# A change to a kernel

A Trainium2 kernel in raw Bass. Each change is traced through the code before it is run; then its result is given, and at the end why.

## The inputs

From the reference program:

~~~python
D_MODEL = 1024
BATCH = 1
SEQ = 256
DEPTH = 2
PL_DIM = 256
N_EVEN = (DEPTH + 1) // 2
N_ODD = DEPTH // 2
CONV_A_WIDTH = D_MODEL
CONV_A_KERNEL = 3
GDN_HEADS = 8
GDN_HEAD_DIM = 128
GDN_WIDTH = GDN_HEADS * GDN_HEAD_DIM
GDN_CONV_KERNEL = 4
GDN_CHUNK = 64
HGRN_HEAD_DIM = 128
HGRN_WIDTH = 2 * D_MODEL
HGRN_HEADS = HGRN_WIDTH // HGRN_HEAD_DIM
HGRN_CHUNK = 32
EVEN_IN = 4 * CONV_A_WIDTH + 4 * GDN_WIDTH + 2 * GDN_HEADS
EVEN_MIX = CONV_A_WIDTH + GDN_WIDTH
ODD_IN = 4 * HGRN_WIDTH
ODD_MIX = HGRN_WIDTH
DEEPNORM_ALPHA = (2.0 * DEPTH) ** 0.25
DEEPNORM_BETA = (8.0 * DEPTH) ** -0.25
NORM_EPS = 1e-5
N_MIXERS = 2
N_CONV_LAYERS = (DEPTH + 1) // 2
N_ATTN_LAYERS = DEPTH // 2
N_HEADS = 16
HEAD_DIM = D_MODEL // N_HEADS
MOBA_BLOCK = 256
MOBA_TOP_K = 3
Q_CHUNK = 64
CONV_WIDTH = 31
D_FF = 4 * D_MODEL
N_MOD = 6
EPS = 1e-6
_drawn_inputs = setup_inputs
def setup_inputs(seed=0):
    out = dict(first_inputs(seed))
    for name, value in second_inputs(seed + 1).items():
        if name != "x":
            out[name + "_2"] = value
    return out
def setup_inputs(seed=0):
    import zlib
    import numpy as np
    out = dict(_drawn_inputs(seed))
    spreads = {}
    factors = {'a_log': 2.769,
     'gdn_norm_g': 8.0,
     'lower_bounds': 8.0,
     'hgrn_norm_g': 8.0,
     'conv_b_in_2': 8.0,
     'conv_dw_b_2': 8.0,
     'conv_ln_g_2': 3.021,
     'conv_ln_b_2': 8.0,
     'conv_b_out_2': 8.0,
     'attn_q_norm_g_2': 8.0,
     'attn_k_norm_g_2': 8.0}
    for name, (base, spread) in spreads.items():
        noise = np.random.default_rng([zlib.crc32(name.encode()), seed]).standard_normal(out[name].shape)
        drawn = base * np.exp(spread * noise) if base else spread * noise
        out[name] = __import__('jax').numpy.asarray(drawn.astype(out[name].dtype))
    for name, factor in factors.items():
        out[name] = (out[name] * factor).astype(out[name].dtype)
    return out
~~~

## The kernel

This version passes the check below. Parts that the changes do not touch are left out, as marked.

~~~python
import numpy as np
import concourse.bass as bass
from concourse import mybir
from contextlib import ExitStack
T = 256
NR, NS = 3, 3
BW = 16448
ALPHA = 4.0 ** 0.25
NEG = -1.0e30
COLS = [("conv_a_w", 24), ("conv_b_w", 96), ("gdn_g", 1), ("lb", 32), ("hgrn_g", 1), ("ln_g", 16), ("ln_b", 16),
        ("ada_b", 96), ("mix_g", 16), ("mlp_g", 16), ("b_in", 16), ("dw", 248), ("dw_b", 8),
        ("cln_g", 8), ("cln_b", 8), ("b_out", 8), ("qn_g", 1), ("kn_g", 1), ("wbg", 128)]
# ... lines 13 to 25 left out
def constants():
# ... lines 27 to 36 left out
    put("gm", np.concatenate(lv, 1).astype(np.float32))
    k = np.arange(256)[None, :]
    d0 = np.where(j >= i, -(j - i).astype(np.float32), np.float32(NEG))
    d1 = np.where(j + 128 >= k, -(j + 128 - k).astype(np.float32), np.float32(NEG))
    late = np.concatenate([i // 64 == j // 64, d0, d1], 1).astype(np.float32)
# ... lines 42 to 47 stand in the diff
class Signal:
    def __init__(self, name, sem, on=None):
        self.name, self.sem, self.on, self.n = name, sem, on, 0
    def tick(self, *point, on=None, by=1):
        self.n += by
        AT[self.name, point] = self.n
        if on or self.on:
            LATEST[on or self.on] = (self.sem, self.n)
        return self.sem
# ... lines 57 to 65 left out
    def tick(self, *point, on):
        LATEST[on] = self(*point)
        return self.sem
# ... lines 69 to 72 left out
        self.pe, self.ac, self.ve, self.gp = (Signal(name + e, new(name + e), e[1:]) for e in ("_pe", "_ac", "_ve", "_gp"))
class Names:
    pass
def schedule():
    units, slots, where, bank, ada_after = [], [], {}, {}, {}
    turn = [0, 3]
    def add(key, spec, banks=1, end=None):
        if spec is not None:
            where[key] = len(slots)
            slots.append((len(units), end or (key, 1)))
            units.append(spec)
        if banks:
            bank[key] = turn[0] % turn[1]
            turn[0] += 1
# ... lines 87 to 89 left out
    turn[:] = [0, 2]
    fill = []
    for j in range(8):
        fill.append((("a1", j), ("w_in_even", 0, 0, (128 * j, 1024 + 128 * j))))
        fill.append((("a2", j), ("w_in_even", 0, 0, (2048 + 128 * j, 3072 + 128 * j))))
    for n in range(4):
        fill.append((("oa", n), ("w_out_even", 0, 0, 256 * n)))
    for n in range(4):
        fill.append((("zb", n), ("w_in_even", 0, 0, 7168 + 256 * n)))
    for i, (key, spec) in enumerate(fill):
        add(key, spec)
        if 2 <= i < 2 + STREAM_ADA:
            ada_after[where[key]] = (i - 2, len(units))
            units.append(("ada_w", 0, 0, 256 * (i - 2)))
    turn[1] = 3
# ... lines 105 to 124 left out
    def mlp(i):
        for g in range(5):
            if g < 4:
                for n in range(4 * g, 4 * g + 4):
                    add(("w1", i, n), ("mlp_w1", i, 0, 256 * n))
            if g:
# ... lines 131 to 139 stand in the diff
    return units, slots, where, bank, ada_after
def program(nc, xT, wst, wad, cols, rows, crow, pT, cst, late, out, plan):
    f32, fr, i32 = mybir.dt.float32, mybir.dt.float32r, mybir.dt.int32
    ALU, ACT, AX = mybir.AluOpType, mybir.ActivationFunctionType, mybir.AxisListType
    units, slots, where, bank_of, ada_after = schedule()
# ... lines 145 to 148 left out
    ada_unit = {u: n for n, u in ada_after.values()}
    slot_of_unit = {u: p for p, (u, _) in enumerate(slots)}
    ctx = ExitStack()
    with ctx:
# ... lines 153 to 160 left out
        XH = sb("XH", [128, 8, T], fr)
        XL = sb("XL", [128, 8, T], fr)
        YH = sb("YH", [128, 16, T], fr)
        YL = sb("YL", [128, 16, T], fr)
# ... lines 165 to 170 left out
        BIG = sb("BIG", [128, BW])
        RW = sb("RW", [8, 2, T])
        EP = sb("EP", [128, 4])
        PS = [ctx.enter_context(nc.psum_tensor(f"PS{i}", [128, 512], f32)) for i in range(8)]
        S = Names()
        S.raw = [Signal(f"raw{i}", new(f"raw{i}")) for i in range(NR)]
        S.x, S.inp, S.out = Signal("x", new("x")), Signal("inp", new("inp")), Signal("out", new("out"))
        S.p, S.late = [Signal(f"p{i}", new(f"p{i}")) for i in range(2)], Signal("late", new("late"))
        S.ad = [Signal(f"ad{i}", new(f"ad{i}")) for i in range(2)]
        S.mm = Signal("mm", new("mm"), "pe")
        S.hi, S.lo = Signal("hi", new("hi"), "ac"), Signal("lo", new("lo"), "ve")
        S.ah, S.al = Signal("ah", new("ah"), "ac"), Signal("al", new("al"), "ve")
        S.ada = Signal("ada", new("ada"), "ve")
        S.zero = Signal("zero", new("zero"), "gp")
        S.bank = [Bank(f"bank{i}", new(f"bank{i}")) for i in range(8)]
        S.gate, S.qkv, S.ca, S.l2, S.gdn, S.head, S.zb = (Stage(n, new) for n in ("gate", "qkv", "ca", "l2", "gdn", "head", "zb"))
        S.res, S.norm, S.pl, S.hg, S.mod, S.conv, S.mlp, S.att = (
            Stage(n, new) for n in ("res", "norm", "pl", "hg", "mod", "conv", "mlp", "att"))
# ... lines 189 to 194 left out
        def view(off, *shape):
            n = int(np.prod(shape))
            assert off + n <= BW, (off, shape)
            v = BIG[:, off:off + n]
            if len(shape) == 2:
                v = v.rearrange("p (a b) -> p a b", a=shape[0])
            return v
# ... lines 202 to 205 left out
        def two(b):
            return PS[b][:, :].rearrange("p (a b) -> p a b", a=2)
# ... lines 208 to 221 left out
        XHL, YHL, GHL = (XH, XL), (YH, YL), (YH[:, 8:16, :], YL[:, 8:16, :])
# ... lines 223 to 226 left out
        QKV = view(0, 24, T)
# ... lines 228 to 248 left out
        ATT = [view(4096 + 512 * i, 4, 128) for i in range(2)]
# ... lines 250 to 258 left out
        CO = view(7744, 8, T)
        SGC = [view(9792 + 256 * i, 1, T)[:, 0, :] for i in range(2)]
        CO2 = [view(10304 + 256 * i, 1, T)[:, 0, :] for i in range(2)]
        BG = SM[:, 0:8]
        DG = [view(11072 + NP * 128 * i, NP, 128) for i in range(2)]
# ... lines 264 to 273 stand in the diff
        def row(x, h):
            return cs("ident", h, 1, 8).broadcast_to([8, 128])
        def blk(m):
            return slice(m * 128, (m + 1) * 128)
        def tok(c):
            return slice(c * 128, (c + 1) * 128)
        def half(pe, key, hl, k0, n, ready=None):
            p, b = where[key], bank_of[key]
            wh, wl = (w[p % NS][:, :].rearrange("p (k n) -> p k n", k=8) for w in (WH, WL))
            if n == 0:
                pe.wait_ge(*S.lo(p))
                vacate(pe, b, key)
            o = PS[b][:, n * T:(n + 1) * T]
            for k in range(8):
                if ready and n == 0:
                    ready(k)
                h, l = wh[:, k, n * 128:(n + 1) * 128], wl[:, k, n * 128:(n + 1) * 128]
                pe.matmul(o, h, hl[0][:, k0 + k, :], start=(k == 0), stop=False)
                pe.matmul(o, h, hl[1][:, k0 + k, :], start=False, stop=False)
                t = pe.matmul(o, l, hl[0][:, k0 + k, :], start=False, stop=(k == 7))
            t.then_inc(S.mm.tick(key, n), 1)
        def half_tok(pe, key, hl, n, ready=None):
            p, b = where[key], bank_of[key]
            wh, wl = (w[p % NS][:, :].rearrange("p (k n) -> p k n", k=8) for w in (WH, WL))
            if n == 0:
                pe.wait_ge(*S.lo(p))
                vacate(pe, b, key)
            o = PS[b][:, n * T:(n + 1) * T]
            for k in range(8):
                if ready and n == 0:
                    ready(k)
                h, l = (a[:, k, n * 128:(n + 1) * 128] for a in hl)
                pe.matmul(o, h, wh[:, k, :], start=(k == 0), stop=False)
                pe.matmul(o, h, wl[:, k, :], start=False, stop=False)
                t = pe.matmul(o, l, wh[:, k, :], start=False, stop=(k == 7))
            t.then_inc(S.mm.tick(key, n), 1)
        def product(pe, key, hl, k0, ready=None):
            half(pe, key, hl, k0, 0, ready)
            half(pe, key, hl, k0, 1)
        def ramp(pe, keys, hl, k0, ready):
            for key in keys:
                pe.wait_ge(*S.lo(where[key]))
                vacate(pe, bank_of[key], key)
            for k in range(8):
                ready(k)
                for key in keys:
                    b = bank_of[key]
                    wh, wl = (w[where[key] % NS][:, :].rearrange("p (k n) -> p k n", k=8) for w in (WH, WL))
                    for n in range(2):
# ... lines 323 to 327 left out
                        if k == 7:
                            t.then_inc(S.mm.tick(key, n), 1)
        def split_hi(ac, p):
            if p < len(slots):
                u = slots[p][0]
                ac.wait_ge(*S.raw[u % NR](u))
                if p >= NS:
                    ac.wait_ge(*S.mm(*slots[p - NS][1]))
                ac.activation(WH[p % NS][:, :], RAW[u % NR][:, :], ACT.Copy).then_inc(S.hi.tick(p), 1)
# ... lines 337 to 354 left out
        def evicted(key):
            return S.bank[bank_of[key]](key)
        def frees(key):
            return S.bank[bank_of[key]]
        def weave(groups, filler):
            for _ in range(4):
                next(filler, None)
            while groups:
# ... lines 363 to 367 left out
        def sync_program(sp):
# ... lines 369 to 378 left out
            for n in range(4):
                sp.wait_ge(*evicted(("w2", 1, 3, n)))
                sp.dma_start(out[:, 2 * n:2 * n + 2, :], X[:, 2 * n:2 * n + 2, :]).then_inc(S.out.tick(n, by=16), 16)
            sp.wait_ge(*S.out(3))
        def pool_program(gp):
# ... lines 384 to 393 left out
            gp.wait_ge(*S.al("pt", 0))
# ... lines 395 to 404 left out
            for hp in range(2):
                gp.memset(ATT[hp], 0.0).then_inc(S.hg.gp.tick("at", hp), 1)
            for hp in range(8):
# ... lines 408 to 411 left out
                if hp < 6:
                    gp.wait_ge(*S.hg.pe("av", hp))
                    gp.memset(ATT[hp % 2], 0.0).then_inc(S.hg.gp.tick("at", hp + 2), 1)
# ... lines 415 to 436 left out
        def pe_fill(pe):
            for key in FILL:
                for n in range(2):
                    if key[0] == "oa":
                        half(pe, key, YHL, 0, n, (lambda k: pe.wait_ge(*S.al("ya", k // 2))) if key[1] == 0 else None)
# ... lines 442 to 444 left out
        def pe_group(pe, g):
# ... lines 446 to 449 left out
            for w in range(2):
                yield
                sq = view(6144 + 4096 * g + 2048 * w, 4, T)
                pe.wait_ge(*S.l2.ac("sq", g, w))
# ... lines 454 to 549 left out
        def pe_head_sums(pe, g):
            SQ = view(6144 + 4096 * g, 4, T)
            pe.wait_ge(*S.head.ac("sq", g))
# ... lines 553 to 558 left out
        def pe_sum(pe, L):
# ... lines 560 to 562 left out
            pe.matmul(PS[7][:, 0:T], cs("ones"), ACC[:, 1, :], start=False, stop=True).then_inc(S.norm.pe.tick("sum", L), 1)
        def pe_variance(pe, L):
            vacate(pe, 6, "var", L)
            for n in range(4):
                pe.wait_ge(*S.norm.ac("sq", L, n))
                for m in range(2):
                    t = pe.matmul(PS[6][:, 0:T], cs("ones"), SQP[n % 2][:, m, :], start=(n + m == 0), stop=(n == 3 and m == 1))
                t.then_inc(S.norm.pe.tick("sq", L, n), 1)
        def pe_pl(pe, i, ns):
            p = where["pl", i]
            wh, wl = (w[p % NS][:, :].rearrange("p (k n) -> p k n", k=2) for w in (WH, WL))
            if ns[0] == 0:
                pe.wait_ge(*S.lo(p))
                pe.wait_ge(*S.al("pt", i))
            for n in ns:
# ... lines 578 to 585 left out
                t.then_inc(S.mm.tick("pl", i, n), 1)
# ... lines 587 to 611 left out
        BL = {lv: 3 + (lv + 1) % 3 for lv in range(-1, 8)}
# ... lines 613 to 633 left out
        def pe_hg_proj(pe, hp):
            if hp == 0:
                ramp(pe, [("q", 0), ("f", 0)], XHL, 0, lambda k: pe.wait_ge(*S.al("x1", k // 2)))
            for w in ("q", "f", "v", "z")[0 if hp else 2:]:
                for n in range(2):
                    if w == "v":
                        half_tok(pe, (w, hp), XHL, n)
                    else:
                        half(pe, (w, hp), XHL, 0, n)
                    yield
        def pe_out_odd(pe):
            for n in range(4):
                for m in range(2):
                    half(pe, ("oc", n), YHL, 0, m, (lambda k: pe.wait_ge(*S.al("hy", k // 2))) if n == 0 else None)
# ... lines 648 to 668 left out
        def pe_taps(pe, j):
            u, b = U[j % 2], 3 + j % 2
            pe.wait_ge(*S.conv.ac("dg", j))
            pe.wait_ge(*evicted(("glu", j)))
# ... lines 673 to 676 left out
        def pe_mlp(pe, i, L):
            for g in range(5):
                if g < 4:
                    if g == 0:
                        ramp(pe, [("w1", i, 0), ("w1", i, 1)], XHL, 0, lambda k: pe.wait_ge(*S.al(L, k)))
                    for n in range(4 * g if g else 2, 4 * g + 4):
                        product(pe, ("w1", i, n), XHL, 0)
                if g:
# ... lines 685 to 692 stand in the diff
                pe.wait_ge(*S.late("in"))
            for m in range(0, 4, 2):
                b = 3 + m // 2
                vacate(pe, b, "sum", n)
                for i in range(2):
                    t = pe.matmul(PS[b][:, i * T:(i + 1) * T], ones64, sq[:, m + i, :], start=True, stop=True)
                t.then_inc(S.att.pe.tick("sum", n, m), 1)
            yield
            yield
            yield
            def scores(p):
                for hh in range(2):
                    c = 4 * n + p % 2
                    q, k = AQ[64 * hh:64 * hh + 64, c, :], AQ[64 * hh:64 * hh + 64, c + 2, :]
# ... lines 707 to 720 stand in the diff
                    hc = slice(64 * (2 * p + hh), 64 * (2 * p + hh) + 64)
                    o = PS[7][64 * hh:64 * hh + 64, :]
                    pe.matmul(o[:, 0:128], AV2[:, 0, hc], pt[:, hh, 0:128], start=True, stop=True)
# ... lines 724 to 738 stand in the diff
                    bg.remove(x)
        def tensor_program(pe):
            for n in range(12):
                product(pe, ("qkv", n % 3, n // 3), XHL, 0, (lambda k: pe.wait_ge(*S.al("x", k))) if n == 0 else None)
                if n == 0:
# ... lines 744 to 757 left out
            ramp(pe, [("glu", 0), ("glu", 1)], XHL, 0, lambda k: pe.wait_ge(*S.al("r0", k)))
            pe_taps(pe, 0)
            for j in range(2, 8):
                half(pe, ("glu", j), XHL, 0, 0)
                pe_taps(pe, j - 1)
                half(pe, ("glu", j), XHL, 0, 1)
            pe_taps(pe, 7)
            pe_sum(pe, "cln")
            pe_variance(pe, "cln")
            ramp(pe, [("co", 0), ("co", 1)], XHL, 0, lambda k: pe.wait_ge(*S.al("cln", k)))
            for n in range(2, 4):
                product(pe, ("co", n), XHL, 0)
# ... lines 770 to 786 stand in the diff
            for n in range(2, 4):
                product(pe, ("ao", n), YHL, 0)
            pe_sum(pe, "r3")
            pe_mlp(pe, 1, "r3")
        def after(ac, key):
            split_hi(ac, where[key] + NS)
# ... lines 793 to 797 left out
        def ac_qkv(ac, n):
            hp, w, i = n // 3, n % 3, n % 2
            key = ("qkv", w, hp)
            b = bank_of[key]
            ac.wait_ge(*S.mm(key, 1))
            if n >= 2:
                ac.wait_ge(*S.qkv.ac("silu", n - 2))
            ac.activation(CB[i][:, :, 4:260], two(b), ACT.Copy)
            for m in range(2):
                j = w * 8 + 2 * hp + m
                t = ac.activation(AC[i][:, m, :], two(b)[:, m, :], ACT.Copy, scale=col("conv_b_w", j * 4 + 3))
# ... lines 809 to 811 left out
            after(ac, key)
        def ac_gates1(ac):
# ... lines 814 to 818 left out
            ac.activation(GA[:, 0, :], PS[3][0:8, 0:T], ACT.Copy)
# ... lines 820 to 827 left out
        def ac_fill(ac):
            for key in FILL:
                b, j = bank_of[key], key[1]
                yield
                yield
                if key[0] == "a1":
                    ac.wait_ge(*S.mm(key, 1))
                    if j:
                        ac.wait_ge(*evicted(("a1", j - 1)))
                    ac.activation(HS[:, 0, :], two(b)[:, 0, :], ACT.Copy).then_inc(S.ca.ac.tick("h", j), 1)
                if key[0] == "a2":
                    ac.wait_ge(*S.ca.ve("ya", j))
                    ac.activation(ZA[:, j % 2, :], two(b)[:, 1, :], ACT.Copy).then_inc(S.bank[b].tick(key, on="ac"), 1)
                    if j % 2:
# ... lines 842 to 844 left out
                        ac.activation(YH[:, j - 1:j + 1, :], YA, ACT.Copy).then_inc(S.ah.tick("ya", j // 2), 1)
                if key[0] == "zb":
                    ac.wait_ge(*S.mm(key, 1))
                    ac.activation(ZB[j], two(b), ACT.Silu).then_inc(S.bank[b].tick(key, on="ac"), 1)
                after(ac, key)
                if key[0] == "zb" and j % 2:
                    for n in (j - 1, j):
                        ac.wait_ge(*S.zb.ve(n))
                        ac.activation(YH[:, 8 + 2 * n:10 + 2 * n, :], ZB[n], ACT.Copy).then_inc(S.ah.tick("zb", n), 1)
        def ac_group(ac, g):
# ... lines 855 to 858 left out
            for w in range(2):
                j = w * 8 + 4 * g
                base = 6144 + 4096 * g + 2048 * w
                sq, rs = view(base, 4, T), view(base + 1024, 4, T)
                ac.wait_ge(*S.qkv.ac("silu", 11))
                ac.activation(sq, QKV[:, j:j + 4, :], ACT.Square).then_inc(S.l2.ac.tick("sq", g, w), 1)
                yield
                for i in range(2):
                    ac.wait_ge(*S.l2.pe(g, w, i))
                    ac.activation(rs[:, 2 * i:2 * i + 2, :], two(GB[g][i]), ACT.Ln, bias=EPS6).then_inc(S.bank[GB[g][i]].tick("l2", g, w, on="ac"), 1)
                ac.wait_ge(*own("ac"))
                if w == 0:
                    t = ac.activation(rs, rs, ACT.Exp, scale=-0.5, bias=LNQ)
                else:
                    t = ac.activation(rs, rs, ACT.Exp, scale=-0.5)
                t.then_inc(S.l2.ac.tick("rs", g, w), 1)
                yield
            for c in range(2):
# ... lines 877 to 884 left out
                if c == 0:
                    ac.wait_ge(*S.gdn.pe("kv", g))
                    ac.activation(QD, grp(b1), ACT.Copy).then_inc(S.bank[b1].tick("v", g, c, on="ac"), 1)
                for s in range(1, LEVELS):
                    yield
                    if s > 1:
                        ac.wait_ge(*S.gdn.pe("yy", g, c, s))
                        ac.activation(YY, grp(b2), ACT.Copy).then_inc(S.bank[b2].tick("yy", g, c, s, on="ac"), 1)
                    ac.wait_ge(*S.gdn.pe("m", g, c, s))
                    ac.activation(PP, grp(b0), ACT.Copy).then_inc(S.bank[b0].tick("pp", g, c, s, on="ac"), 1)
# ... lines 895 to 897 left out
                ac.activation(UU, grp(b0), ACT.Copy).then_inc(S.bank[b0].tick("uu", g, c, on="ac"), 1)
                yield
                if c == 0:
                    ac.wait_ge(*S.gdn.pe("ku", g))
                    ac.activation(SS, grp(b1), ACT.Copy).then_inc(S.bank[b1].tick("ss", g, on="ac"), 1)
                ac.wait_ge(*S.gdn.pe("o", g, c))
                ac.activation(QKV[:, 4 * g:4 * g + 4, tok(c)], grp(b2), ACT.Copy).then_inc(S.bank[b2].tick("o", g, c, on="ac"), 1)
            ac.wait_ge(*own("ac"))
            ac.activation(view(6144 + 4096 * g, 4, T), OT[:, 4 * g:4 * g + 4, :], ACT.Square).then_inc(S.head.ac.tick("sq", g), 1)
# ... lines 907 to 909 left out
        def ac_head(ac, g):
            RS = view(7168 + 4096 * g, 4, T)
            ac.preload_act_table_set(OPEN)
            for m in range(0, 4, 2):
                b = GB[g][m // 2]
                ac.wait_ge(*S.head.pe(g, m))
                ac.activation(RS[:, m:m + 2, :], two(b), ACT.Ln, scale=1.0 / 128, bias=EPS5).then_inc(S.bank[b].tick("head", g, on="ac"), 1)
            ac.wait_ge(*own("ac"))
            ac.activation(RS, RS, ACT.Exp, scale=-0.5).then_inc(S.head.ac.tick("rs", g), 1)
        def ac_square(ac, L, n, src):
            if n >= 2:
                ac.wait_ge(*(S.norm.pe("sq", L, n - 2) if L[1] in "nl" else S.norm.ve("acc", L, 1)))
            ac.activation(SQP[n % 2], src[:, 2 * n:2 * n + 2, :], ACT.Square).then_inc(S.norm.ac.tick("sq", L, n), 1)
# ... lines 923 to 926 left out
        def ac_mean(ac, L):
            ac.wait_ge(*S.norm.pe("sum", L))
            ac.preload_act_table_set(OPEN)
            ac.activation(NMU, PS[7][:, 0:T], ACT.Copy, scale=1.0 / 1024).then_inc(S.bank[7].tick("mu", L, on="ac"), 1)
        def ac_variance(ac, L, eps):
# ... lines 932 to 934 left out
            ac.wait_ge(*S.norm.pe("sq", L, 3))
            ac_rstd(ac, L, eps, 6)
        def ac_rms_mod(ac, L, sh):
            ac.wait_ge(*S.norm.pe("sum", L))
# ... lines 939 to 942 left out
        def ac_pl(ac, i, ns):
            for n in ns:
                key = ("pl", i, n)
                ac.wait_ge(*S.mm(*key))
                ac.activation(PL[:, 2 * n:2 * n + 2, :], two(bank_of[key]), ACT.Copy).then_inc(frees(key).tick(key, on="ac"), 1)
        def ac_layer_end(ac, i):
            L = f"ln{i}"
            ac.wait_ge(*S.p[i]("in"))
            ac.wait_ge(*S.mm(("oa", 3) if i == 0 else ("oc", 3), 1))
            ac.activation(YH[:, 0:2, :], PTB, ACT.Copy).then_inc(S.ah.tick("pt", i), 1)
# ... lines 953 to 956 left out
            ac.wait_ge(*S.mm(("ob", 3) if i == 0 else ("od", 3), 1))
# ... lines 958 to 962 left out
            for n in range(4):
# ... lines 964 to 966 left out
                ac.wait_ge(*S.mm(key, 1))
                if n >= 2:
                    ac.wait_ge(*S.res.ve("gate", i, n - 2))
                ac.activation(SG[n % 2], two(bank_of[key]), ACT.Sigmoid).then_inc(frees(key).tick(key, on="ac"), 1)
# ... lines 971 to 973 left out
                if i == 0:
                    ac.activation(XH[:, 2 * n:2 * n + 2, :], X[:, 2 * n:2 * n + 2, :], ACT.Copy).then_inc(S.ah.tick("x1", n), 1)
# ... lines 976 to 979 left out
        def ac_hg_proj(ac, hp):
            i = hp % 2
            for w in ("q", "f", "v", "z"):
# ... lines 983 to 986 left out
                ac.wait_ge(*S.mm(key, 1))
# ... lines 988 to 1012 left out
        def ac_attend(ac, hp):
# ... lines 1014 to 1019 left out
            ac.activation(HSQ, two(6), ACT.Square).then_inc(S.bank[6].tick("o", hp, on="ac"), 1)
        def ac_hg_norm(ac, hp):
# ... lines 1022 to 1025 left out
            ac.activation(HR, two(7), ACT.Ln, scale=1.0 / 128, bias=EPS5).then_inc(S.bank[7].tick("hn", hp, on="ac"), 1)
            ac.wait_ge(*own("ac"))
            ac.activation(HR, HR, ACT.Exp, scale=-0.5).then_inc(S.hg.ac.tick("rs", hp), 1)
        def ac_hg_y(ac, hp):
            ac.wait_ge(*S.hg.ve("y", hp))
            ac.activation(YH[:, 2 * hp:2 * hp + 2, :], OH[hp % 2], ACT.Copy).then_inc(S.ah.tick("hy", hp), 1)
        def ac_level_out(ac, hp, lv):
            b, at = BL[lv], ATT[hp % 2]
# ... lines 1034 to 1037 left out
            if lv == 5:
                ac.wait_ge(*S.bank[BL[4]]("lv", hp, 4))
                ac.activation(at[0:32, :, 32:64], half_[0:32, :, 0:32], ACT.Copy)
                t = ac.activation(at[64:96, :, 96:128], half_[64:96, :, 32:64], ACT.Copy)
            if lv == 6:
                t = ac.activation(at[0:64, :, 64:128], half_[0:64, :, :], ACT.Copy)
            if lv == 7:
                t = ac.activation(AT2[hp % 2], grp(b)[:, 0:2, :], ACT.Copy)
            t.then_inc(S.bank[b].tick("lv", hp, lv, on="ac"), 1)
        def ac_hgrn(ac):
# ... lines 1048 to 1071 left out
            for n in range(4):
                after(ac, ("od", n))
        def ac_conv(ac):
            for j in range(8):
                key = ("glu", j)
                ac.wait_ge(*S.mod.ve("bg"))
                if j >= 2:
                    ac.wait_ge(*S.conv.pe("taps", j - 2))
                for q in range(NP):
                    t = ac.activation(DG[j % 2][:, q, :], cs("ident"), ACT.Copy, scale=col("dw", 31 * j + NV + q))
                t.then_inc(S.conv.ac.tick("dg", j), 1)
                ac.activation(X[:, j, :], X[:, j, :], ACT.Identity, bias=BG[:, j:j + 1]).then_inc(S.conv.ac.tick("x", j), 1)
                after(ac, key)
                ac.wait_ge(*S.mm(key, 1))
                if j >= 2:
                    ac.wait_ge(*evicted(("glu", j - 2)))
                ac.activation(SGC[j % 2], two(bank_of[key])[:, 1, :], ACT.Sigmoid, bias=col("b_in", 8 + j)).then_inc(S.conv.ac.tick("sg", j), 1)
            ac_mean(ac, "cln")
            ac_variance(ac, "cln", EPS6)
            for k in range(8):
# ... lines 1092 to 1094 left out
                ac.activation(XH[:, k, :], CO[:, k, :], ACT.Copy).then_inc(S.ah.tick("cln", k), 1)
        def ac_gated(ac, key, n, L):
            if L:
                if n == 3:
                    ac.preload_act_table_set(OPEN)
                ac.wait_ge(*evicted(key))
                ac_square(ac, L, n, X)
        def ac_mlp(ac, i, Lnext):
            for g in range(5):
                if g < 4:
                    for n in range(4 * g, 4 * g + 4):
                        key, o, r = ("w1", i, n), 8 * (g % 2) + 2 * (n % 4), RL[n % 2]
                        after(ac, key)
                        ac.wait_ge(*S.mm(key, 1))
                        if n >= 2:
                            ac.wait_ge(*S.al("h", i, n - 2))
                        ac.activation(r, two(bank_of[key]), ACT.Relu).then_inc(frees(key).tick(key, on="ac"), 1)
                        if g >= 2 and n % 4 == 0:
                            ac.wait_ge(*S.mm(("w2", i, g - 2, 3), 1))
                        ac.wait_ge(*S.mlp.ve("r2", i, n))
                        ac.activation(YH[:, o:o + 2, :], r, ACT.Copy).then_inc(S.ah.tick("h", i, n), 1)
                if g:
                    for n in range(4):
                        key = ("w2", i, g - 1, n)
                        if g < 4 or n < 3:
# ... lines 1120 to 1138 stand in the diff
                ac.activation(rs[:, m:m + 2, :], two(b), ACT.Ln, scale=1.0 / 64, bias=EPS6).then_inc(S.bank[b].tick("sum", n, on="ac"), 1)
            yield
            ac.wait_ge(*S.bank[4]("sum", n))
            ac.activation(rs, rs, ACT.Exp, scale=-0.5).then_inc(S.att.ac.tick("rs", n), 1)
            yield
            yield
            def rest(p):
                sc = SCB[p % 2]
                mx, rsum = (MXS[p % 2][:, a:a + 4].rearrange("p (h q) -> p h q", h=2) for a in (0, 4))
                ac.wait_ge(*S.att.ve("mx", p))
                for hh in range(2):
                    ac.activation(sc[:, hh, 0:128], sc[:, hh, 0:128], ACT.Exp, bias=mx[:, hh, 0:1], scale=0.125, accum_out=rsum[:, hh, 0:1])
# ... lines 1151 to 1173 stand in the diff
                ac.activation(XH[:, k, :], X[:, k, :], ACT.Copy).then_inc(S.ah.tick("x", k), 1)
            for p in range(NS):
                split_hi(ac, p)
            ac.wait_ge(*S.inp(3))
            ac.activation(CB1[:, :], CB1[:, :], ACT.Silu).then_inc(S.gate.ac.tick("cond"), 1)
# ... lines 1179 to 1191 left out
            for n in range(4):
                after(ac, ("ob", n))
# ... lines 1194 to 1197 left out
            after(ac, ("gate", 1, 3))
            ac_conv(ac)
            for n in range(4):
                if n < 3:
                    after(ac, ("co", n))
                ac_gated(ac, ("co", n), n, "r1")
            ac_rms_mod(ac, "r1", mod(0, 3))
            after(ac, ("co", 3))
# ... lines 1206 to 1222 stand in the diff
                if n < 3:
                    after(ac, ("ao", n))
                ac_gated(ac, ("ao", n), n, "r3")
            ac_rms_mod(ac, "r3", mod(1, 3))
            after(ac, ("ao", 3))
            ac_mlp(ac, 1, None)
        def then(ve, key):
            split_lo(ve, where[key] + NS)
# ... lines 1231 to 1265 left out
        def ve_qkv(ve, n):
            hp, w, i = n // 3, n % 3, n % 2
            key = ("qkv", w, hp)
            ve.wait_ge(*evicted(key))
# ... lines 1270 to 1278 left out
        def ve_fill(ve):
            owed = ("qkv", 2, 3)
            for key in FILL:
                b, j = bank_of[key], key[1]
                yield
                if owed:
                    then(ve, owed)
                owed = key
                yield
                if key[0] == "a1":
# ... lines 1289 to 1293 left out
                    ve.tensor_tensor(CH[:, 0, 4:260], two(b)[:, 1, :], HS[:, 0, :], ALU.mult).then_inc(S.bank[b].tick(key, on="ve"), 1)
# ... lines 1295 to 1301 left out
                if key[0] == "a2":
                    ve.wait_ge(*S.mm(key, 1))
# ... lines 1304 to 1306 left out
                    ve.tensor_tensor(YA[:, j % 2, :], two(b)[:, 0, :], AA[:, 0, :], ALU.mult).then_inc(S.ca.ve.tick("ya", j), 1)
# ... lines 1308 to 1317 left out
            then(ve, owed)
        def ve_residual(ve, key, first):
            n = key[1]
            x = X[:, 2 * n:2 * n + 2, :]
            ve.wait_ge(*S.mm(key, 1))
            if first:
                t = stt(ve, x, x, ALPHA, two(bank_of[key]), ALU.mult, ALU.add)
            else:
                t = ve.tensor_tensor(x, x, two(bank_of[key]), ALU.add)
            t.then_inc(frees(key).tick(key, on="ve"), 1)
        def ve_sum_pairs(ve, L, n, src, prev):
            ve.wait_ge(*own("ve"))
            if n == 1:
                ve.tensor_tensor(ACC, prev, src, ALU.add).then_inc(S.norm.ve.tick("acc", L, n), 1)
            if n > 1:
                ve.tensor_tensor(ACC, ACC, src, ALU.add).then_inc(S.norm.ve.tick("acc", L, n), 1)
        def ve_mean_pairs(ve, L, n, src):
            ve_sum_pairs(ve, L, n, src[:, 2 * n:2 * n + 2, :], src[:, 0:2, :])
        def ve_square_pairs(ve, L, n):
            ve.wait_ge(*S.norm.ac("sq", L, n))
            ve_sum_pairs(ve, L, n, SQP[n % 2], SQP[0])
        def ve_group(ve, g):
# ... lines 1340 to 1343 left out
            for w in range(2):
                j = w * 8 + 4 * g
                src, rs = QKV[:, j:j + 4, :], view(6144 + 4096 * g + 2048 * w + 1024, 4, T)
                yield
                yield
                ve.wait_ge(*S.l2.ac("rs", g, w))
                ve.tensor_tensor(src, src, rs, ALU.mult).then_inc(S.l2.ve.tick(g, w), 1)
# ... lines 1351 to 1406 left out
        def ve_head(ve, g):
            RS, o = view(7168 + 4096 * g, 4, T), OT[:, 4 * g:4 * g + 4, :]
            ve.wait_ge(*S.head.ac("rs", g))
            stt(ve, o, o, col("gdn_g"), RS, ALU.mult, ALU.mult).then_inc(S.head.ve.tick(g), 1)
        def ve_zb(ve, n):
            for i in (n, n + 1):
                ve.wait_ge(*evicted(("zb", i)))
# ... lines 1414 to 1419 left out
        def ve_variance(ve, L, src):
            ve.wait_ge(*S.bank[7]("mu", L))
            ve.wait_ge(*own("ve"))
            for n in range(4):
                ve.tensor_tensor(XC[:, 2 * n:2 * n + 2, :], src[:, 2 * n:2 * n + 2, :], bm(NMU, 2), ALU.subtract).then_inc(S.norm.ve.tick("xc", L, n), 1)
        def ve_scaled(ve, L, gain, src, lo):
            ve.wait_ge(*S.norm.ac("rstd", L))
            ve.wait_ge(*own("ve"))
            for k in range(9):
                if k < 8:
                    stt(ve, XC[:, k, :], src[:, k, :], gain(k), NRS, ALU.mult, ALU.mult).then_inc(S.norm.ve.tick("v", L, k), 1)
# ... lines 1431 to 1437 left out
        def ve_layer_end(ve, i):
            L = f"ln{i}"
            ve.wait_ge(*S.ah("pt", i))
            ve.tensor_tensor(YL[:, 0:2, :], PTB, YH[:, 0:2, :].bitcast(f32), ALU.subtract).then_inc(S.al.tick("pt", i), 1)
# ... lines 1442 to 1446 left out
            for n in range(4):
                key, sg, x = ("gate", i, n), SG[n % 2], X[:, 2 * n:2 * n + 2, :]
                ve.wait_ge(*evicted(key))
# ... lines 1450 to 1461 left out
        def ve_hg_proj(ve, hp):
# ... lines 1463 to 1470 left out
            ve.wait_ge(*evicted(("f", hp)))
# ... lines 1472 to 1515 left out
        def ve_level_out(ve, hp, lv):
            if lv >= 5:
                return
            b, at = BL[lv], ATT[hp % 2]
            if lv < 0:
                ve.wait_ge(*S.hg.gp("at", hp))
# ... lines 1522 to 1532 left out
        def ve_hg_y(ve, hp):
            o = OH[hp % 2]
            ve.wait_ge(*S.hg.ac("rs", hp))
            stt(ve, o, o, col("hgrn_g"), HR, ALU.mult, ALU.mult).then_inc(S.hg.ve.tick("n", hp), 1)
            ve.wait_ge(*own("ve"))
            ve.wait_ge(*evicted(("z", hp)))
# ... lines 1539 to 1542 left out
        def ve_hgrn(ve):
# ... lines 1544 to 1566 left out
            for m in range(4):
                ve_residual(ve, ("od", m), False)
                ve_mean_pairs(ve, "ln1", m, X)
                if m < 3:
                    then(ve, ("od", m))
        def ve_mods(ve, i):
# ... lines 1573 to 1579 left out
            if i == 0:
                ve.wait_ge(*own("ve"))
                ve.tensor_tensor(BG, col("b_out", 0, 8), mod(0, 2), ALU.mult).then_inc(S.mod.ve.tick("bg"), 1)
# ... lines 1583 to 1589 left out
        def ve_conv(ve):
            for j in range(8):
                key = ("glu", j)
                u, c2 = U[j % 2], CO2[j % 2]
                if j:
                    ve_taps(ve, j - 1)
                    then(ve, ("glu", j - 1))
# ... lines 1597 to 1601 left out
                stt(ve, u[:, 30:286], two(bank_of[key])[:, 0, :], col("b_in", j), SGC[j % 2], ALU.add, ALU.mult).then_inc(frees(key).tick(key, on="ve"), 1)
# ... lines 1603 to 1610 left out
                ve.tensor_tensor(CO[:, j, :], CO[:, j, :], c2, ALU.add).then_inc(S.conv.ve.tick(j, "sum"), 1)
            ve_taps(ve, 7)
            then(ve, ("glu", 7))
# ... lines 1614 to 1616 left out
        def ve_gated(ve, key, i, q, n, L):
            ve.wait_ge(*S.mm(key, 1))
            for m in range(2):
                k = 2 * n + m
                t = stt(ve, X[:, k, :], two(bank_of[key])[:, m, :], mod(i, q)[:, k:k + 1], X[:, k, :], ALU.mult, ALU.add)
            t.then_inc(frees(key).tick(key, on="ve"), 1)
            if L:
                ve_square_pairs(ve, L, n)
        def ve_mlp(ve, i, Lnext):
            a = SIDE_ADA
            for g in range(5):
                if i == 0 and g == 4:
                    ve_mods(ve, 1)
                if g < 4:
                    for n in range(4 * g, 4 * g + 4):
                        key, o, r = ("w1", i, n), 8 * (g % 2) + 2 * (n % 4), RL[n % 2]
                        ve.wait_ge(*evicted(key))
# ... lines 1634 to 1640 left out
                        then(ve, key)
                if g:
                    for n in range(4):
                        key = ("w2", i, g - 1, n)
                        ve_gated(ve, key, i, 5, n, Lnext if g == 4 else None)
                        if i == 0 and n % 2 and a < 48:
                            side_ada(ve, a)
# ... lines 1648 to 1655 stand in the diff
            ve.wait_ge(*S.att.ac("rs", n))
            for m, nm in ((0, "qn_g"), (2, "kn_g")):
                t = stt(ve, src[:, m:m + 2, :], src[:, m:m + 2, :], col(nm), rs[:, m:m + 2, :], ALU.mult, ALU.mult)
            t.then_inc(S.att.ve.tick("n", n), 1)
            yield
            def scores(p):
                sc, mx = SCB[p % 2], MXS[p % 2][:, 0:4].rearrange("p (h q) -> p h q", h=2)
                if p == 0:
                    ve.wait_ge(*S.late("in"))
                if p >= 2:
                    ve.wait_ge(*S.att.pe("tr", p - 2, 1))
                for hh in range(2):
                    slope = float(2.0 ** (-0.5 * (2 * p + hh + 1)))
                    ve.wait_ge(*S.att.pe("s", p, hh))
                    stt(ve, sc[:, hh, :], dist, slope * 8.0, PS[3 + hh][:, 0:384], ALU.mult, ALU.add).then_inc(S.bank[3 + hh].tick("s", p, on="ve"), 1)
                ve.wait_ge(*own("ve"))
                ve.tensor_reduce(mx[:, :, 0], sc[:, :, 0:128], AX.X, ALU.max)
                ve.tensor_reduce(mx[:, :, 1], sc[:, :, 128:384], AX.X, ALU.max).then_inc(S.att.ve.tick("m", p), 1)
                ve.wait_ge(*own("ve"))
                ve.tensor_scalar(MXS[p % 2][:, 0:4], MXS[p % 2][:, 0:4], -0.125, None, ALU.mult).then_inc(S.att.ve.tick("mx", p), 1)
            def rest(p):
                sc, rsum = SCB[p % 2], MXS[p % 2][:, 4:8].rearrange("p (h q) -> p h q", h=2)
                ve.wait_ge(*S.att.ac("ex", p))
                ve.reciprocal(MXS[p % 2][:, 4:8], MXS[p % 2][:, 4:8]).then_inc(S.att.ve.tick("rc", p), 1)
# ... lines 1680 to 1698 stand in the diff
                ve.tensor_tensor(XL[:, k, :], X[:, k, :], XH[:, k, :].bitcast(f32), ALU.subtract).then_inc(S.al.tick("x", k), 1)
            for p in range(NS):
                split_lo(ve, p)
            for n in range(12):
                ve_qkv(ve, n)
# ... lines 1704 to 1707 left out
                if n < 11:
                    then(ve, ("qkv", n % 3, n // 3))
# ... lines 1710 to 1714 left out
            for n in range(4):
                ve_residual(ve, ("ob", n), False)
                ve_mean_pairs(ve, "ln0", n, X)
                if n < 3:
                    then(ve, ("ob", n))
# ... lines 1720 to 1723 left out
            then(ve, ("gate", 1, 3))
            ve_conv(ve)
            for n in range(4):
                ve_gated(ve, ("co", n), 0, 2, n, "r1")
                if n < 3:
                    then(ve, ("co", n))
            ve_rms_mod(ve, "r1", mod(0, 4), mod(0, 3))
            then(ve, ("co", 3))
# ... lines 1732 to 1747 stand in the diff
            for n in range(4):
                ve_gated(ve, ("ao", n), 1, 2, n, "r3")
                if n < 3:
                    then(ve, ("ao", n))
            ve_rms_mod(ve, "r3", mod(1, 4), mod(1, 3))
            then(ve, ("ao", 3))
# ... lines 1754 to 1774 left out
def kernel(**inputs):
# ... lines 1776 to 1800 left out
    names = {n: (n if n in a else n + "_2") for n in
             ("w_in_even", "w_out_even", "w_in_odd", "w_out_odd", "w_pl", "w_pl_gate", "ada_w", "conv_w_in", "conv_w_out",
              "attn_w_qkv", "attn_w_o", "mlp_w1", "mlp_w2")}
# ... lines 1804 to 1833 left out
~~~

## The check

Each version is built for the chip and then run in the instruction-level simulator with its race detector on. The run must end, and the outputs must be finite and agree with the reference within bounds. A version can fail by a data race, a semaphore race, a deadlock, NaN or inf, wrong values, a read of memory that it has not written, or a refusal by the build. The simulator fills memory that was never written with NaN and refuses most reads of bytes that still belong to an earlier tile.

## Change 1, to the kernel above

~~~diff
--- before.py
+++ after.py
@@ -42,6 +42,7 @@
     return f, late
 LEVELS = 7
 STREAM_ADA = 18
+QK = [(w, n) for n in range(4) for w in range(2)]
 SIDE_ADA = 34
 AT = {}
 LATEST = {}
@@ -131,9 +132,8 @@
                 for n in range(4):
                     add(("w2", i, g - 1, n), ("mlp_w2", i, 8 * (g - 1), 256 * n))
     mlp(0)
-    for n in range(4):
-        for w in range(3):
-            add(("at", w, n), ("attn_w_qkv", 0, 0, 1024 * w + 256 * n))
+    for w, n in QK + [(2, n) for n in range(4)]:
+        add(("at", w, n), ("attn_w_qkv", 0, 0, 1024 * w + 256 * n))
     for n in range(4):
         add(("ao", n), ("attn_w_o", 0, 0, 256 * n))
     mlp(1)
@@ -264,10 +264,10 @@
         RL = [view(7168 + 512 * j, 2, T) for j in range(2)]
         AQ = view(4096, 16, T)
         AV2 = view(8192, 2, 1024)
-        NB = [(view(10240 + 2048 * i, 4, T), view(11264 + 2048 * i, 4, T)) for i in range(2)]
+        NSQ, NRT = view(10240, 4, T), view(11264, 4, T)
         ones64, dist = LATE[:, 0:128], LATE[:, 128:512]
         SCB = [view(768 * i, 2, 384) for i in range(2)]
-        PTA = [view(1536 + 768 * i, 2, 384) for i in range(2)]
+        PTA = [view((1536, 2304, 3072, 12288, 13056, 13824)[i], 2, 384) for i in range(6)]
         MXS = [SM[:, 200 + 8 * i:208 + 8 * i] for i in range(2)]
         def mod(i, q):
             return MOD[:, 48 * i + 8 * q:48 * i + 8 * q + 8]
@@ -685,8 +685,8 @@
                     for n in range(4):
                         product(pe, ("w2", i, g - 1, n), YHL, 8 * ((g - 1) % 2),
                                 (lambda k: pe.wait_ge(*S.al("h", i, 4 * (g - 1) + k // 2))) if n == 0 else None)
-        def pe_att(pe, n):
-            sq = NB[n % 2][0]
+        def pe_att(pe, n, done):
+            sq = NSQ
             yield
             pe.wait_ge(*S.att.ac("sq", n))
             if n == 0:
@@ -707,14 +707,29 @@
                     vacate(pe, 3 + hh, "s", p)
                     pe.matmul(PS[3 + hh][:, 0:128], q[:, 0:128], k[:, 0:128], start=True, stop=True)
                     pe.matmul(PS[3 + hh][:, 128:384], q[:, 128:256], k, start=True, stop=True).then_inc(S.att.pe.tick("s", p, hh), 1)
-            def values(p):
-                sc, pt = SCB[p % 2], PTA[p % 2]
+            def turn(p):
+                sc = SCB[p % 2]
                 pe.wait_ge(*S.att.ve("sc", p))
                 for hh in range(2):
                     vacate(pe, 5 + hh, "pt", p)
                     for q in range(3):
                         t = tr(pe, PS[5 + hh][:, blk(q)], sc[:, hh, blk(q)])
                     t.then_inc(S.att.pe.tick("tr", p, hh), 1)
+                done.add(p)
+            pe.wait_ge(*S.att.ve("n", n))
+            scores(2 * n)
+            yield
+            yield
+            scores(2 * n + 1)
+            turn(2 * n)
+            yield
+            yield
+            turn(2 * n + 1)
+        def pe_values(pe, n, done):
+            for p in (2 * n, 2 * n + 1):
+                while p not in done:
+                    yield
+                pt = PTA[p % 6]
                 pe.wait_ge(*S.bank[6]("pt", p))
                 vacate(pe, 7, "y", p)
                 for hh in range(2):
@@ -724,15 +739,7 @@
                     pe.matmul(o[:, 128:256], AV2[:, 0, hc], pt[:, hh, 128:256], start=True, stop=False)
                     t = pe.matmul(o[:, 128:256], AV2[:, 1, hc], pt[:, hh, 256:384], start=False, stop=True)
                 t.then_inc(S.att.pe.tick("pv", p), 1)
-            pe.wait_ge(*S.att.ve("n", n))
-            scores(2 * n)
-            yield
-            yield
-            scores(2 * n + 1)
-            values(2 * n)
-            yield
-            yield
-            values(2 * n + 1)
+                yield
         def run_steps(bg):
             for x in list(bg):
                 if next(x, "end") == "end":
@@ -770,17 +777,20 @@
             pe_sum(pe, "r1")
             pe_mlp(pe, 0, "r1")
             pe_sum(pe, "r2")
-            bg = []
+            bg, done = [], set()
             ramp(pe, [("at", 0, 0), ("at", 1, 0)], XHL, 0, lambda k: pe.wait_ge(*S.al("r2", k)))
+            bg.append(pe_att(pe, 0, done))
+            for w, n in QK[2:]:
+                for m in range(2):
+                    half(pe, ("at", w, n), XHL, 0, m)
+                    run_steps(bg)
+                if w:
+                    bg.append(pe_att(pe, n, done))
             for n in range(4):
-                for w in range(0 if n else 2, 3):
-                    for m in range(2):
-                        if w == 2:
-                            half_tok(pe, ("at", w, n), XHL, m)
-                        else:
-                            half(pe, ("at", w, n), XHL, 0, m)
-                        run_steps(bg)
-                bg.append(pe_att(pe, n))
+                for m in range(2):
+                    half_tok(pe, ("at", 2, n), XHL, m)
+                    run_steps(bg)
+                bg.append(pe_values(pe, n, done))
             while bg:
                 run_steps(bg)
             ramp(pe, [("ao", 0), ("ao", 1)], YHL, 0, lambda k: pe.wait_ge(*S.bank[7]("y", k)))
@@ -1120,19 +1130,19 @@
                             after(ac, key)
                         if g == 4:
                             ac_gated(ac, key, n, Lnext)
-        def ac_att(ac, n):
-            sq, rs = NB[n % 2]
+        def ac_att(ac, n, done):
+            sq, rs = NSQ, NRT
             src = AQ[:, 4 * n:4 * n + 4, :]
             ac.wait_ge(*evicted(("at", 1, n)))
             if n == 0:
                 ac.wait_ge(*S.ada(47))
-            if n >= 2:
-                ac.wait_ge(*S.att.pe("sum", n - 2, 2))
+            if n:
+                ac.wait_ge(*S.att.pe("sum", n - 1, 2))
             ac.activation(sq, src, ACT.Square).then_inc(S.att.ac.tick("sq", n), 1)
             yield
             ac.preload_act_table_set(OPEN)
-            if n >= 2:
-                ac.wait_ge(*S.att.ve("n", n - 2))
+            if n:
+                ac.wait_ge(*S.att.ve("n", n - 1))
             for m in range(0, 4, 2):
                 b = 3 + m // 2
                 ac.wait_ge(*S.att.pe("sum", n, m))
@@ -1151,23 +1161,28 @@
                     t = ac.activation(sc[:, hh, 128:384], sc[:, hh, 128:384], ACT.Exp, bias=mx[:, hh, 1:2], scale=0.125,
                                       accum_out=rsum[:, hh, 1:2])
                 t.then_inc(S.att.ac.tick("ex", p), 1)
-            def values(p):
-                pt = PTA[p % 2]
+            def turn(p):
                 for hh in range(2):
                     ac.wait_ge(*S.att.pe("tr", p, hh))
-                    if p >= 2 and hh == 0:
-                        ac.wait_ge(*S.att.pe("pv", p - 2))
-                    ac.activation(pt[:, hh, :], PS[5 + hh][:, 0:384], ACT.Copy).then_inc(S.bank[5 + hh].tick("pt", p, on="ac"), 1)
+                    if p >= 6 and hh == 0:
+                        ac.wait_ge(*S.att.pe("pv", p - 6))
+                    ac.activation(PTA[p % 6][:, hh, :], PS[5 + hh][:, 0:384], ACT.Copy).then_inc(S.bank[5 + hh].tick("pt", p, on="ac"), 1)
+                done.add(p)
+            yield
+            rest(2 * n)
+            yield
+            turn(2 * n)
+            yield
+            rest(2 * n + 1)
+            yield
+            turn(2 * n + 1)
+        def ac_values(ac, n, done):
+            for p in (2 * n, 2 * n + 1):
+                while p not in done:
+                    yield
                 ac.wait_ge(*S.att.pe("pv", p))
                 ac.activation(YH[:, p, :], PS[7][:, 0:T], ACT.Copy).then_inc(S.ah.tick("at", p), 1)
-            yield
-            rest(2 * n)
-            yield
-            values(2 * n)
-            yield
-            rest(2 * n + 1)
-            yield
-            values(2 * n + 1)
+                yield
         def scalar_program(ac):
             ac.wait_ge(*S.x("all"))
             for k in range(8):
@@ -1206,17 +1221,17 @@
             ac_mlp(ac, 0, "r2")
             ac_rms_mod(ac, "r2", mod(1, 0))
             after(ac, ("w2", 0, 3, 3))
-            bg = []
-            for n in range(4):
-                for w in range(3):
-                    key = ("at", w, n)
-                    run_steps(bg)
-                    run_steps(bg)
-                    after(ac, key)
-                    ac.wait_ge(*S.mm(key, 1))
-                    o = AV2[:, :, 256 * n:256 * n + 256] if w == 2 else AQ[:, 4 * n + 2 * w:4 * n + 2 * w + 2, :]
-                    ac.activation(o, two(bank_of[key]), ACT.Copy).then_inc(frees(key).tick(key, on="ac"), 1)
-                bg.append(ac_att(ac, n))
+            bg, done = [], set()
+            for w, n in QK + [(2, n) for n in range(4)]:
+                key = ("at", w, n)
+                run_steps(bg)
+                run_steps(bg)
+                after(ac, key)
+                ac.wait_ge(*S.mm(key, 1))
+                o = AV2[:, :, 256 * n:256 * n + 256] if w == 2 else AQ[:, 4 * n + 2 * w:4 * n + 2 * w + 2, :]
+                ac.activation(o, two(bank_of[key]), ACT.Copy).then_inc(frees(key).tick(key, on="ac"), 1)
+                if w:
+                    bg.append((ac_att if w == 1 else ac_values)(ac, n, done))
             while bg:
                 run_steps(bg)
             for n in range(4):
@@ -1648,8 +1663,8 @@
                             a += 1
                         if i or g < 4 or n < 3:
                             then(ve, key)
-        def ve_att(ve, n):
-            rs, src = NB[n % 2][1], AQ[:, 4 * n:4 * n + 4, :]
+        def ve_att(ve, n, done):
+            rs, src = NRT, AQ[:, 4 * n:4 * n + 4, :]
             yield
             yield
             yield
@@ -1680,19 +1695,23 @@
                 ve.wait_ge(*own("ve"))
                 ve.tensor_tensor(sc[:, :, 0:128], sc[:, :, 0:128], bc(rsum[:, :, 0], 128), ALU.mult)
                 ve.tensor_tensor(sc[:, :, 128:384], sc[:, :, 128:384], bc(rsum[:, :, 1], 256), ALU.mult).then_inc(S.att.ve.tick("sc", p), 1)
-            def values(p):
+            scores(2 * n)
+            yield
+            rest(2 * n)
+            yield
+            scores(2 * n + 1)
+            done.add(2 * n)
+            yield
+            rest(2 * n + 1)
+            yield
+            done.add(2 * n + 1)
+        def ve_values(ve, n, done):
+            for p in (2 * n, 2 * n + 1):
+                while p not in done:
+                    yield
                 ve.wait_ge(*S.ah("at", p))
                 ve.tensor_tensor(YL[:, p, :], PS[7][:, 0:T], YH[:, p, :].bitcast(f32), ALU.subtract).then_inc(S.bank[7].tick("y", p, on="ve"), 1)
-            scores(2 * n)
-            yield
-            rest(2 * n)
-            yield
-            scores(2 * n + 1)
-            values(2 * n)
-            yield
-            rest(2 * n + 1)
-            yield
-            values(2 * n + 1)
+                yield
         def vector_program(ve):
             for k in range(8):
                 ve.wait_ge(*S.ah("x", k))
@@ -1732,16 +1751,15 @@
             ve_mlp(ve, 0, "r2")
             ve_rms_mod(ve, "r2", mod(1, 1), mod(1, 0))
             then(ve, ("w2", 0, 3, 3))
-            bg = []
-            owed = None
-            for n in range(4):
-                for w in range(3):
-                    run_steps(bg)
-                    if owed:
-                        then(ve, owed)
-                    owed = ("at", w, n)
-                    run_steps(bg)
-                bg.append(ve_att(ve, n))
+            bg, done, owed = [], set(), None
+            for w, n in QK + [(2, n) for n in range(4)]:
+                run_steps(bg)
+                if owed:
+                    then(ve, owed)
+                owed = ("at", w, n)
+                run_steps(bg)
+                if w:
+                    bg.append((ve_att if w == 1 else ve_values)(ve, n, done))
             then(ve, owed)
             while bg:
                 run_steps(bg)
~~~

### Trace

1. The diff in order.
 - `QK` adds a pair order (q,k for n=0..3).
 - `schedule()` now puts the `at` slots as q0,k0,q1,k1,q2,k2,q3,k3,v0..v3.
 - `NB` becomes one pair, `NSQ` at 10240 and `NRT` at 11264. `PTA` grows to six buffers at 1536, 2304, 3072, 12288, 13056, 13824.
 - PE: `values` is split into `turn` (inside `pe_att`) and a separate generator `pe_values`; the driver loop is reordered and `done` added.
 - ACT: `ac_att` waits on n-1 instead of n-2; `turn` uses `PTA[p % 6]` and `pv` p-6; `ac_values` is separate; new driver loop.
 - DVE: `ve_att` and `ve_values` are split; new driver loop.

2. Space. `AQ` is 4096..8192, `AV2` 8192..10240, `NSQ` 10240..11264, `NRT` 11264..12288, `PTA[3..5]` 12288..14592, `PTA[0..2]` 1536..3840, `SCB` 0..1536. None overlap, and 14592 < 16448. Some of what else lives at 3072..3840 or 14336..14592 is in left-out lines; nothing printed shows a live conflict.

3. Key numbering: k0=q0, k1=k0 projection, k2=q1, k3, k4=q2, k5, k6=q3, k7, k8=v0, k9=v1, k10=v2, k11=v3. Three weight slots: `after(ac, key)` and `then(ve, key)` split slot key+3. PE needs `S.lo(k4)` at k4; the lo split is `then(k1)`, run in DVE's k2 trip, and the hi split is `after(k1)`, run in ACT's k1 trip. Both come earlier, so this closes.

4. Single `NSQ`/`NRT`: can ACT overwrite them early? Square(n) waits `S.att.pe("sum", n - 1, 2)`, the last sum read. Ln(n) waits `S.att.ve("n", n - 1)`, the last read of `rs`. Closed.

5. Deadlock, first trips. Steps per generator: PE 2=sums, 5=scores(2n), 7=scores(2n+1)+turn(2n), 9=turn(2n+1). ACT 1=square, 2=Ln, 3=Exp, 6=rest(2n), 7=turn, 8=rest, 9=turn. DVE 4=normalise, 5=scores, 6=rest, 7=scores, 8=rest, 9=done. All advance two steps per key.
 At k4, ACT runs att0 step 6, `rest(0)`, waiting `mx` 0. DVE gives that in its k4 step 5 from PE's `s` 0, issued after k4's first half. That half needs only k1's eviction from the bank and `lo(k4)`. ACT then runs att1 step 2, needing PE's sum(1), issued after k4's second half once DVE has freed bank 3 from `s` 0. It resolves.

6. Middle and last trips. At k5 PE's `scores(1)` needs bank 3 freed by ACT's Ln(1), done in ACT's k4 trip; `turn(0)` needs `sc` 0 from DVE's k4 step 6. At k6 DVE `scores(2)` waits `tr` (0,1), issued by PE at k5. At k11 ACT `turn(6)` waits `pv` 0, issued by PE after k9's first half. `pv` 1 needs bank 7 freed by `y` 0, which DVE gives in its k9 trip. No cycle appears.

7. Six `PTA` buffers: turn(6) reuses buffer 0 after `pv` 0, turn(7) buffer 1 after `pv` 1; ACT is strict FIFO in its queue and the semaphores cover PE's reads. Closed.

8. Removed order around `AV2`. `pe_values` reads `AV2[:, 0, hc]` and `AV2[:, 1, hc]`; for p=0 and p=1 these are columns 0:256, written by ACT's eviction `o = AV2[:, :, 256 * n:256 * n + 256] if w == 2` of k8. Which wait stands between them?
 The waits in `pe_values` are `pe.wait_ge(*S.bank[6]("pt", p))` and `vacate(pe, 7, "y", p)`. There is no `evicted(("at", 2, n))`.
 Before the change, `ac_att(n)` was appended after all three evictions of group n, so the `pt` increment followed the v copy in ACT's order and carried it. Now `pt` 0 is ticked by `turn(0)` in ACT's k5 trip, while v0 is copied in its k8 trip. The `pt` value is reached well before the copy.

9. Is the copy covered some other way by the time PE runs `pv` 0? PE issues it after the first half of k9. The PE waits up to there:
 - `S.lo(k9)`: from `then(k6)` and `after(k6)`, before k8's copy.
 - bank of k9: bank turn of three, so previous tenant k6, evicted in ACT's k6 trip.
 - att2 step 7: `scores(5)` needs bank 3 freed by Ln(3), and `turn(4)` needs `sc` 4, which follows `rest(4)`. On ACT, Ln(3) is att3 step 2 and rest(4) is att2 step 6, both in the second `run_steps(bg)` of k8, before `after(ac, key)` and the copy.
 - bank 7 for `y` 0: the earlier tenant, the r2 statistics, which is older still.
 No wait reaches the v0 copy. PE may read `AV2` while, or before, ACT writes it.

10. Do later pairs share it? p=1 waits through `y` 0, which follows `ah("at", 0)` in ACT's k9 trip, after v0's copy, so it is ordered. p=2 needs v1 (k9): `y` 1 follows ACT's k9 `run_steps`, before k9's copy, and `pt` 2 is older. p=6 has the same shape: `pt` 6 is in ACT's k11 runs, and PE's tail `turn(7)` waits on `sc` 7 from `rest(7)`, also ahead of v3's copy. So the first value product of each group is unordered with its V write. The Trainium skill's overview states that engines run in parallel and synchronise only through semaphores, and calls unsynced access a real hazard.

11. Weighing. Slots, banks and the single norm buffers hold, and no cycle was found. The certain fault is the missing order between ACT's write of `AV2` and PE's `pv` reads in SBUF. Timing may let the copy finish first, so the values may be right, but a race detector judges by ordering, not timing. Forecast: the run is reported for a data race on `AV2` at the first value product.

Verdict before the run: it fails with a data race (chance of passing: 4 in 100).

### Result

The version failed with a data race.

~~~text
RaceCondition: Single-core race (core 0)
READ(BIG) without proper synchronization with prior op WRITE(BIG) which is Activation instruction #772, but this READ is only synchronized with Activation instructions through #770.
Prior Instruction I-2202 : ACT Activation wait:S[s_mm]>=290 out=[dt.float32@BIG_set+8192:[[16448, 128], [1024, 2], [1, 256]]] in=[dt.float32@PS1_set:[[512, 128], [1, 512]], 0, 1, 0] func=ActivationFunctionType.Copy  update:S[s_bank1]++1
Current Instruction I-14053 :  PE Matmult wait:S[s_bank7]>=31 out=[dt.float32@PS7_set:[[512, 64], [1, 128]]] in=[dt.float32@BIG_set+1536:[[16448, 128], [1, 128]], dt.float32@BIG_set+8192:[[16448, 128], [1, 64]]] start_tensor_calc=True stop_tensor_calc=True tile_size=(128, 64) tile_position=(0, 0) 
~~~

## Trying a fix

Steps 8 to 10 found this. Activation #772 (I-2202, PS1 to BIG+8192, `s_bank1` increment) is v0's copy into `AV2`. Matmult I-14053, waiting `s_bank7` >= 31, is `pv` 0, covered only through #770. `pe_values` must wait for its own group's V eviction.

~~~diff
--- before.py
+++ after.py
@@ -727,4 +727,5 @@
             turn(2 * n + 1)
         def pe_values(pe, n, done):
+            pe.wait_ge(*evicted(("at", 2, n)))
             for p in (2 * n, 2 * n + 1):
                 while p not in done:
~~~

The wait runs once per group, before both of its value products, so all four groups are covered. It closes no cycle: ACT's copy of v0 needs PE work only up to the steps after k8's second half, and PE waits after k9's first half; v3's copy likewise precedes the tail. Later ticks of that bank follow later PE products. The remaining risk is an unprinted tenant under the enlarged `PTA`, or a fault hidden behind this one. Chance of passing: 86 in 100.

The patched version passed the check.

The run confirms that one wait for each group's V eviction closes the race and leaves no deadlock in the simulator; the patched version was not run on a chip. The patch cures the fault with the order that the data needs, and keeps the new key order, the single norm buffers and the six `PTA` buffers. No other printed place needs the same wait. The unprinted tenants near `PTA` stay unread, though the check found no fault there.

## Why change 1 failed

The rule comes from the Trainium skill's overview, which says that engines run in parallel and synchronise only through semaphores: each operand of a PE product needs a wait that reaches its writer. Before the change the `pt` wait served `AV2` too, since ACT's in-order queue put the V copy ahead of that increment. A chip is exposed too, since PE could read old bytes if ACT lags; this was not tried on a chip.

The trace in hindsight. Steps 8 to 10 decided it, and they hold: `pt` is older than the V copy, and step 9 finds no other wait that reaches it.

Step 10's further pairs (p=2 and p=6) follow from the code, but the message names only p=0. Step 2's neighbours in `BIG`, and the `vacate` body behind steps 9 and 10, rest on left-out lines. The passing patched version settles steps 5 and 6 on deadlock, and the buffers of steps 2, 4 and 7, for the simulator.

To carry over. When a change moves a consumer's producer chain ahead of another write that the same in-order queue used to complete first, list each operand of the consumer and find the wait that now covers its writer; here `pt` no longer stood for the V copy.
